# A change to a kernel

A Trainium2 kernel in raw Bass. Each change is traced through the code before it is run; then its result is given, and at the end why.

## The inputs

From the reference program:

~~~python
D_MODEL = 1024
BATCH = 1
SEQ = 256
DEPTH = 1
GRID_W = 64
CTX_LEN = 256
N_BRANCH = 3
D_BR = D_MODEL // 2
HY_ORDER = 2
HY_BANDS = 16
HY_POS_DIM = 1 + 2 * HY_BANDS
HY_FILTER_HID = 64
HY_DECAY_SLOW = 3.07
HY_DECAY_FAST = 15.35
FN_GROUPS = 4
FN_GROUP_W = D_BR // FN_GROUPS
ML_HEADS = 4
ML_HD = D_BR // ML_HEADS
ML_CHUNK = 128
ML_FGATE_LO = 3.0
ML_FGATE_HI = 6.0
P_HY = 3 * D_BR
P_FN = D_BR
P_ML = 4 * D_BR
P_MLG = 4 * ML_HEADS
P_GATE = N_BRANCH * D_MODEL
OFF_FN = P_HY
OFF_ML = OFF_FN + P_FN
OFF_MLG = OFF_ML + P_ML
OFF_GATE = OFF_MLG + P_MLG
P_TOT = OFF_GATE + P_GATE
MOE_GROUPS = 4
MOE_PER_GROUP = 4
MOE_EXPERTS = MOE_GROUPS * MOE_PER_GROUP
MOE_TOPK = 2
EXPERT_HID = D_MODEL // 4
EPS = 1e-6
DEPTH_2 = 2
HEAD_DIM = 64
D_MIX = D_MODEL
A_HEADS = (3 * D_MIX) // (8 * HEAD_DIM)
A_WIDTH = A_HEADS * HEAD_DIM
IDX_HEADS = 4
IDX_DIM = HEAD_DIM
DSA_TOPK_MAX = 256
B_HEADS = D_MIX // (4 * HEAD_DIM)
B_QK_DIM = HEAD_DIM // 2
B_WIDTH = B_HEADS * HEAD_DIM
def setup_inputs(seed=0):
    out = dict(first_inputs(seed))
    for name, value in second_inputs(seed + 1).items():
        if name != "x":
            out[name + "_2"] = value
    return out
def setup_inputs(seed=0):
    import zlib
    import numpy as np
    out = dict(_drawn_inputs(seed))
    spreads = {}
    factors = {'norm1_w': 3.059,
     'norm2_w': 5.322,
     'hy_f_freq': 3.845,
     'ml_conv_b': 8.0,
     'ml_norm_w': 5.69,
     'moe_rg_b': 8.0,
     'moe_re_b': 8.0,
     'diff_lambda_2': 3.7,
     'diff_subln_2': 8.0,
     'g_attn_2': 6.464,
     'g_ffn_2': 5.451,
     'g_final_2': 5.578}
    for name, (base, spread) in spreads.items():
        noise = np.random.default_rng([zlib.crc32(name.encode()), seed]).standard_normal(out[name].shape)
        drawn = base * np.exp(spread * noise) if base else spread * noise
        out[name] = __import__('jax').numpy.asarray(drawn.astype(out[name].dtype))
    for name, factor in factors.items():
        out[name] = (out[name] * factor).astype(out[name].dtype)
    return out
~~~

## The kernel

This version passes the check below. Parts that the changes do not touch are left out, as marked.

~~~python
import math
from contextlib import ExitStack
import concourse.bass as bass
import numpy as np
from concourse import mybir
F32 = mybir.dt.float32
I32 = mybir.dt.int32
ALU = mybir.AluOpType
ACT = mybir.ActivationFunctionType
AX = mybir.AxisListType
P = 128
T = 256
NT = T // P
D = 1024
KD = D // P
# ... lines 16 to 27 left out
A_H, B_H, C_H, HD = 6, 4, 6, 64
# ... lines 29 to 31 left out
EPS, SUB_EPS = 1e-6, 1e-5
# ... lines 33 to 66 left out
    for name, src, at, n in COLS:
# ... lines 68 to 138 left out
MERGE_ORDER = (2, 1, 0)
# ... lines 140 to 152 left out
def half_done(sem, p, half):
    name = PASSES[p]
    if half and name not in ("k", "v"):
        return sem("units_used"), USED["in1"][IN1_UNIT[name]]
    return sem("half_mm"), sum(1 + (PASSES[i] in ("k", "v")) for i in range(p)) + 1 + half
# ... lines 158 to 215 left out
for _i, (_n, _j) in enumerate(RELEASES):
# ... lines 217 to 228 left out
R_PJ, R_FM, R_SM, R_PT, R_IX, R_SEL, R_ROT = 0, 5512, 10376, 12424, 13448, 13960, 14480
R_SG, R_AT = 0, 512
R_MG, R_MA, R_MT, R_YA, R_HE, R_SE, R_ST, R_YE, R_IOTA, R_MW, R_YB, R_ROW = 0, 2048, 4096, 6144, 8192, 9728, 9920, 10944, 11968, 12096, 12288, 14400
FM_COLS = (0, 128, 256, 384, 320, 512, 640, 768, 704, 836, 964, 1092, 1220, 1604, 1732, 1860, 1988, 2116, 2244)
FM_QA, FM_KA, FM_QI, FM_KI, FM_QB, FM_KB, FM_QC, FM_KC = 0, (3, 4), 5, (7, 8), 9, 11, 13, 16
NFM = len(FM_COLS)
TURNS = {"index": (5, 9), "B": (9, 13), "A": (0, 4), "A_last": (4, 5), "C0": (13, 15), "C1": (15, 17), "C2": (17, 19)}
TURN_BANK = {"index": 4, "B": 4, "A": 6, "A_last": 7, "C0": 2, "C1": 2, "C2": 2}
def turned_count(l, name):
    return len(TURNS) * l + list(TURNS).index(name) + 1
# ... lines 239 to 244 stand in the diff
PAIRS, TILE = {4: (0, 2, 1, 3), 2: (0, 1)}, {4: 1, 2: 2}
LAM_INIT = [0.8 - 0.6 * math.exp(-0.3 * l) for l in range(2)]
def build(nc, A, blob_in, out):
    with ExitStack() as ctx:
        def sb(name, shape, dt=F32):
            return ctx.enter_context(nc.sbuf_tensor(name, shape, dt))
        sems = {}
        def sem(name):
            if name not in sems:
                sems[name] = ctx.enter_context(nc.semaphore(name))
            return sems[name]
# ... lines 256 to 260 left out
        hT = sb("hT", [P, KD, T])
# ... lines 262 to 266 left out
        subln = sb("subln", [P, 2, HD])
        lamt = sb("lamt", [P, 8])
# ... lines 269 to 279 left out
        st = sb("st", [P, 16])
# ... lines 281 to 288 left out
        dn = sb("dn", [P, 16])
        posi = sb("posi", [P, NT], I32)
        posf = sb("posf", [P, NT])
        ang = rt[:, :, :].rearrange("p b n -> p (b n)")[:, 0:96].rearrange("p (a b n) -> p a b n", a=4, b=NT)
# ... lines 293 to 301 stand in the diff
        def const(name, n=P):
            o, w = CONST[name]
            return blob[0:n, o:o + w]
        def const2(name):
            return const(name).rearrange("p (b n) -> p b n", b=NT)
        def region(off, *shape):
            n = int(np.prod(shape))
            v = arena[:, off:off + n]
            if len(shape) == 1:
                return v
            names = "abcd"[:len(shape)]
# ... lines 313 to 318 stand in the diff
                                 for n, r in (("w1", 33), ("w2", 64), ("vec", 64), ("feats", 33)))
        fa, fb, fc, fd = (region(R_FT + 256 * i, T)[0:64] for i in range(4))
        fw3 = grow[0:64, :, :].rearrange("p a n -> p (a n)")
        wmlg = grow[:, 1, 768:1024].rearrange("p (k n) -> p k n", k=KD)
# ... lines 323 to 335 left out
        xn2 = xn[:, :].rearrange("p (b n) -> p b n", b=NT)
        hTc = late[:, :].rearrange("p (k n) -> p k n", k=KD)
        all_ps = ps[:, :, :].rearrange("p b n -> p (b n)")
# ... lines 339 to 342 left out
        cells = ring[:, :, :].rearrange("p s n -> p (s n)").rearrange("p (c n) -> p c n", c=NCELL)
        DMA2 = 32
        used = sem("units_used")
# ... lines 346 to 351 stand in the diff
            return arena[:, at_:at_ + DBR]
        def sq(b, o, ri):
            at_ = R_SQ + o * 2048 + b * 1024 + ri * DBR
# ... lines 355 to 359 left out
        def _(sp):
# ... lines 361 to 365 left out
            def columns(s, src, width, of=ring, ready=full):
                dst = of[:, s, 0:KD * width].rearrange("p (k n) -> p k n", k=KD)
                for a, b in ((0, 3), (3, 6), (6, 8)):
                    sp.dma_start(dst[:, a:b, :], src[a * P:b * P, :].rearrange("(k p) n -> p k n", p=P)).then_inc(ready[s], 16)
            def chunk(s, wg, wu, wd):
                for i, w in enumerate((wg, wu)):
# ... lines 372 to 375 left out
            def straight(name, j):
# ... lines 377 to 380 left out
                elif name == "ada1":
                    columns(s, A["w_ada_2"][0, :, h], 512, quads, quad_full)
                elif name == "ada2":
                    columns(s, A["w_ada_2"][1, :, h], 512)
                elif name == "in1":
# ... lines 386 to 397 left out
            def gate_and_branch(s, j):
                k, half = MERGE_ORDER[j // 2], j % 2
                src = A["w_in"][0, :, GATE0 + (2 * k + half) * 512:GATE0 + (2 * k + half + 1) * 512]
                dst = ring[:, s, 0:4096].rearrange("p (k n) -> p k n", k=KD)
# ... lines 402 to 412 left out
            def gate_up_cell(name, step, k):
# ... lines 414 to 417 left out
                for i, (w1, w2) in enumerate(((g1, g2), (u1, u2))):
                    dst = cells[:, cell, i * width:(i + 1) * width]
# ... lines 420 to 422 left out
                    else:
                        sp.dma_start(dst, w2[job, rows, base:base + width]).then_inc(cell_full[cell], 16)
            def down_cell(name, step, m):
# ... lines 426 to 428 left out
                dst = cells[:, cell, :].rearrange("p (r n) -> p r n", r=2)
                base = 1024 * c
                for r in range(2):
# ... lines 432 to 435 left out
                    sp.dma_start(dst[:, r, :], src).then_inc(cell_full[cell], 16)
# ... lines 437 to 451 left out
            for b in range(NT):
                sp.wait_ge(sem("y_final"), b + 1)
                sp.dma_start(out[0, b * P:(b + 1) * P, :], xn2[:, b, :]).then_inc(sem("stored"), 16)
            sp.wait_ge(sem("stored"), 16 * NT)
        @block.gpsimd
        def _(pool):
# ... lines 458 to 463 left out
            pool.dma_start(rowv[:, :], A["b_in"][0, ML0 + 2 * DBR:MLG0].partition_broadcast(P)).then_inc(sem("rows_in"), 16)
            pool.dma_start(mlnw[:, :], A["ml_norm_w"][0].partition_broadcast(P)).then_inc(sem("rows_in"), 16)
            pool.dma_start(rb1[:, 0:4], A["moe_rg_b"][0].partition_broadcast(P)).then_inc(sem("rows_in"), 16)
            pool.dma_start(rb1[:, 4:20], A["moe_re_b"][0].partition_broadcast(P)).then_inc(sem("rows_in"), 16)
            pool.dma_start(rw[:, :, 0:4], A["moe_rg_w"][0].rearrange("(k p) n -> p k n", p=P)).then_inc(sem("rows_in"), 16)
            pool.dma_start(rw[:, :, 4:20], A["moe_re_w"][0].rearrange("(k p) n -> p k n", p=P)).then_inc(sem("rows_in"), 16)
            pool.dma_start(subln[:, :, :].rearrange("p a b -> p (a b)"),
                           A["diff_subln_2"].rearrange("a b -> (a b)").partition_broadcast(P)).then_inc(sem("rows_in"), 16)
            pool.dma_start(posi[:, :], A["positions_2"][0].rearrange("(b p) -> p b", p=P), allow_slow_non_contiguous=True).then_inc(sem("rows_in"), 16)
# ... lines 473 to 480 left out
            for i, name in enumerate(("moe1", "moe2")):
# ... lines 482 to 485 left out
                with pool.Else():
                    pool.wait_ge(sem(f"{name}_index"), 1)
                    pool.wait_ge(sem(f"{name}_stored"), 16 * (MOE_JOBS[name] - 1))
                    for t_ in range(picked[name]):
                        for b in range(NT):
                            dst = region((R_YA, R_YB)[t_], NT, D)[:, b, :]
# ... lines 492 to 496 left out
        def _(pe):
# ... lines 498 to 617 left out
            def piece(p, i):
# ... lines 619 to 621 left out
                src, half = source(p), i // 2
# ... lines 623 to 876 left out
            branch_of(8)
            gates_of(10)
            branch_of(9)
# ... lines 880 to 892 stand in the diff
                            last.then_inc(used, 1)
                    if b == 0:
                        last.then_inc(sem("first_rows_mm"), 1)
            def chunk_mm(s, n, first, last_, src=hT, cols=T, base=4, between=None):
# ... lines 897 to 908 left out
                for hb in range(2):
                    pe.wait_ge(sem("act_ready"), n + 1 + hb)
                    for b in range(cols // P):
                        for half in range(2):
                            o = 4096 + hb * 1024 + half * 512
                            m_ = mm(ps[:, base + 2 * b + half, :], region(R_AT, 2, T)[:, hb, b * P:(b + 1) * P],
# ... lines 915 to 918 left out
            def moe_mm(name, i):
# ... lines 920 to 925 left out
                for b in range(NT):
                    for s_ in range(b + 1):
# ... lines 928 to 972 left out
                def spread(p):
                    b, half = divmod(p, 2)
# ... lines 975 to 1052 left out
            def router(name, i):
                for r in range(2):
                    pe.wait_ge(sem("hT_high" if r else "hT_low"), 2 * TRS.index(name) + 2)
                    for g in range(4):
                        last = mm(ps[32 * g:32 * g + 32, 3, 0:T], rw[:, 4 * r + g, :], hT[:, 4 * r + g, :], start=r == 0, stop=r == 1)
# ... lines 1058 to 1064 left out
            out_proj("out1", macc)
            turn("x2")
            router("x2", 0)
            moe_mm("moe1", 0)
            for l in range(2):
# ... lines 1070 to 1076 stand in the diff
                    w, entry = IN2_COLS[j][1], PLAN[f"in2_{l}"][0][j]
                    if b == 0 and ks[0] == 0:
                        unit(entry)
                        if j >= 2:
                            pe.wait_ge(sem("pj_in"), 6 * l + j - 1)
                    for k in ks:
                        if j == 0 and b == 0:
                            hT_part(f"a{l}", k)
                        last = mm(ps[:, 2 * (j % 2) + b, 0:w], hT[:, k, b * P:(b + 1) * P], w512(entry[0], k, 0, w, w),
                                  start=k == 0, stop=k == KD - 1)
                    if b and ks[-1] == KD - 1:
                        last.then_inc(used, 1)
                whole, first, second = range(KD), range(KD // 2), range(KD // 2, KD)
                def turn_heads(name):
                    i0, i1 = TURNS[name]
                    for i in range(i0, i1):
                        for b in range(NT):
                            o = (i - i0) * T + b * P
                            last = nc.tensor.transpose(ps[:, TURN_BANK[name] + o // 512, o % 512:o % 512 + P],
                                                       pj[:, b, FM_COLS[i]:FM_COLS[i] + P], ident)
                    last.then_inc(sem("fm_mm"), 1)
                def heads_turned(name):
                    pe.wait_ge(sem("fm_in"), turned_count(l, name))
                def index_scores():
                    heads_turned("index")
                    for qb in range(NT):
                        ns = (qb + 1) * P
                        for h in range(4):
                            p0 = 64 * (h % 2)
                            last = mm(ps[:, 4 + 2 * qb + h % 2, (h // 2) * T:(h // 2) * T + ns],
                                      fm[p0:p0 + 64, FM_QI + h // 2, qb * P:(qb + 1) * P], fm[p0:p0 + 64, FM_KI[h % 2], 0:ns],
                                      start=True, stop=True)
                        last.then_inc(sem("ix_mm"), 1)
                def scores(j):
                    br, h0, n, qb = JOBS[j]
                    ns = (qb + 1) * P
                    if j:
                        pe.wait_ge(sem("masked"), jobs0 + (j if j <= 4 else j - 1))
                    for k in range(n):
                        if br == "B":
                            tile = k
                            q_, k_ = one_head[h0 // 4][:, k, :], fm[:, FM_KB + h0 // 4, :]
                        else:
                            i, tile = PAIRS[n][k], TILE[n] * k
                            h = h0 + i
                            rows = slice(64 * (h % 2), 64 * (h % 2) + 64)
                            q_ = fm[rows, (FM_QA if br == "A" else FM_QC) + h // 2, :]
                            k_ = fm[rows, FM_KA[h % 2] if br == "A" else FM_KC + h // 2, :]
                        last = mm(ps[:, SCORE_BANK[j] + tile // 2, (tile % 2) * T:(tile % 2) * T + ns],
                                  q_[:, qb * P:(qb + 1) * P], k_[:, 0:ns], start=True, stop=True)
                    last.then_inc(sem("s_mm"), 1)
                def probs_turn(j):
                    br, h0, n, qb = JOBS[j]
                    if br == "B":
                        pe.wait_ge(sem("probs"), 4 * l + j + 1)
                    else:
                        pe.wait_ge(sem("exped"), jobs0 + j + 1)
                    if j == 4:
# ... lines 1135 to 1141 stand in the diff
                def values(j):
                    br, h0, n, qb = JOBS[j]
                    pe.wait_ge(sem("pt_in"), jobs0 + j + 1)
                    if j:
                        pe.wait_ge(sem("o_in"), jobs0 + j)
                    for i in range(n // 2 if br == "B" else n):
                        v_ = {"A": O_VA, "B": O_VB + (h0 // 2 + i) * HD, "C": O_VC + (h0 + PAIRS[n][i]) * HD}[br]
                        for sbk in range(qb + 1):
                            last = mm(ps[:, OUT_BANK[j], i * HD:(i + 1) * HD], pt[:, i, sbk, :], pj[:, sbk, v_:v_ + HD],
                                      start=sbk == 0, stop=sbk == qb)
                    last.then_inc(sem("o_mm"), 1)
# ... lines 1153 to 1158 left out
                turn_heads("index")
# ... lines 1160 to 1166 left out
                turn_heads("B")
                project(3, 1, first)
                heads_turned("B")
                pe.wait_ge(sem("qb_masked"), l + 1)
                scores(0)
                project(3, 1, second)
                scores(1)
                project(4, 0, first)
                pe.wait_ge(sem("roped"), 4 * l + 3)
                turn_heads("A")
                project(4, 0, second)
                heads_turned("A")
                turn_heads("A_last")
                probs_turn(0)
                scores(2)
                project(4, 1, first)
                heads_turned("A_last")
                values(0)
                probs_turn(1)
                scores(3)
                project(4, 1, second)
                values(1)
                project(5, 0, whole)
                probs_turn(2)
                scores(4)
                project(5, 1, whole)
                values(2)
# ... lines 1194 to 1220 stand in the diff
                        ada(2, c, 2)
                        s = unit(entry)
                        chunk_mm(s, 2 * c + 2, c == 0, c == NCH - 1, between=(lambda: ada(2, NA - 1, 2)) if c == NCH - 1 else None)
            pe.wait_ge(sem("rw2_in"), 16)
# ... lines 1225 to 1227 left out
        def _(act):
            ac = nc.scalar.activation
            def sqrt_of(i, width, src, dst):
                act.wait_ge(sem("ms"), i)
                ac(dst, src, ACT.Sqrt).then_inc(sem("std"), 1)
            def row_std(src, b, at, scale=1.0):
                ac(region(R_MA, D), src[:, b, :], ACT.Square, scale=scale, accum_out=st[:, at + b:at + b + 1])
                act.drain()
                ac(st[:, at + 2 + b:at + 3 + b], st[:, at + b:at + b + 1], ACT.Sqrt, scale=1.0 / D, bias=const("eps")
                   ).then_inc(sem("row_std"), 1)
            def block_stds(c, again=False):
                ac(warm[:, :], const("ones")[:, 0:1], ACT.Sqrt)
                for b in range(NT):
                    act.wait_ge(sem("block_in"), NT * c + b + 1)
                    row_std(x, b, 0)
                    if again:
                        act.wait_ge(sem("row_scaled"), b + 1)
                        row_std(xn2, b, 8, st[:, 4 + b:5 + b])
# ... lines 1246 to 1253 left out
            def turned(n, dst, gain, shift, bank=4):
                act.wait_ge(sem("turned"), 2 * n)
                for k in range(KD // 2, KD):
                    last = ac(dst[:, k, :], ps[:, bank + k // 2, (k % 2) * T:(k % 2 + 1) * T], ACT.Identity,
                              bias=shift[:, k:k + 1], scale=gain[:, k:k + 1])
                    if k % 2:
                        last.then_inc(sem("hT_high"), 1)
            def strip_in(i):
# ... lines 1262 to 1264 left out
                ac(quads[:, s, 4096:4608], ps[:, 2, :], ACT.Copy).then_inc(sem("strip_in"), 1)
# ... lines 1266 to 1282 left out
            for b in range(NT):
                ac(region(R_EXP + 2048 * b, 2048), region(R_DEC, 2048), ACT.Exp, scale=const("tneg")[:, b:b + 1]).then_inc(sem("decay"), 1)
# ... lines 1285 to 1290 left out
            def z_in(name, half):
                p = PASSES.index(name)
                act.wait_ge(*half_done(sem, p, half))
                dst, b0 = targets[name]
# ... lines 1295 to 1297 left out
            def spectrum_in(i):
                o, ri = ((1, 0), (1, 1), (0, 0), (0, 1))[i]
                act.wait_ge(sem("spectra_mm"), i + 1)
                ac(kf[:, o, ri, :], ps[:, 6:8, :].rearrange("p b n -> p (b n)"), ACT.Copy).then_inc(sem("spectra_in"), 1)
            def ml_exp(j):
                act.wait_ge(sem("ml_w"), j + 1)
                w = xn[:, (j % 2) * 1024:(j % 2 + 1) * 1024]
                ac(w, w, ACT.Exp).then_inc(sem("ml_exp"), 1)
# ... lines 1306 to 1319 left out
            ac(srow, ps[:, 6:8, :].rearrange("p b n -> p (b n)"), ACT.Copy).then_inc(sem("filter_rows_in"), 1)
# ... lines 1321 to 1344 left out
            ac(gm, gm, ACT.Ln, bias=1.0).then_inc(sem("function_done"), 1)
            strip_in(15)
            act.wait_ge(sem("ml_cols_mm"), 1)
            ac(en[:, :].rearrange("p (b d h) -> p b d h", b=NT, d=2),
               ps[:, 4, 0:128].rearrange("p (b d x) -> p b d x", b=NT, d=2)[:, :, :, 0:NH], ACT.Exp, scale=-1.0).then_inc(sem("ml_cols"), 1)
# ... lines 1350 to 1361 left out
            def gate_sigmoid(n):
                k, half = MERGE_ORDER[n // 4], (n // 2) % 2
# ... lines 1364 to 1366 left out
                for i in range(2):
                    last = ac(sgm[:, n % 2, i, :], ps[:, 2 * (n % 2), i * T:(i + 1) * T], ACT.Sigmoid,
                              bias=col("bg", k * 8 + half * 4 + 2 * (n % 2) + i))
                last.then_inc(sem("mg_sig"), 1)
            def hyena_rows(o):
                act.wait_ge(sem("hy_t"), o + 1)
                ac(vt, ps[:, 4:6, :], ACT.Copy).then_inc(sem("hy_rows"), 1)
            act.wait_ge(sem("fnet_mm"), 1)
            ac(xn[:, :], all_ps[:, 2048:4096], ACT.Copy).then_inc(sem("fnet_in"), 1)
            gate_sigmoid(0)
            act.wait_ge(sem("fnet_mm"), 2)
            ac(z[:, ZFN:ZFN + 4, :], ps[:, 4:6, :].rearrange("p b (a n) -> p (b a) n", a=2), ACT.Copy).then_inc(sem("fnet_in"), 1)
            gate_sigmoid(1)
            act.wait_ge(sem("ml_t"), 1)
            ac(z[:, ZQ:ZQ + 4, :], ps[:, 6:8, :].rearrange("p b (a n) -> p (b a) n", a=2), ACT.Copy).then_inc(sem("ml_yT"), 1)
# ... lines 1382 to 1388 left out
            ac(lamt[:, 0:4], lamt[:, 0:4], ACT.Exp).then_inc(sem("function_done"), 1)
# ... lines 1390 to 1397 left out
            def moe_silu(name, i):
# ... lines 1399 to 1404 left out
                def he_in(j, x0):
                    act.wait_ge(sem(f"{name}_gathered"), j + 1)
                    for k in range(KD // 2, KD):
                        last = ac(he[:, j % 2, k, :], ps[:, x0 + k // 4, (k % 4) * CAP:(k % 4 + 1) * CAP], ACT.Identity,
                                  bias=mod[:, 24 + k:25 + k], scale=ga[:, 8 + k:9 + k])
# ... lines 1410 to 1441 left out
                def large_rows(rounds, s):
                    act.wait_ge(used, rounds * units + dn[s][-1][3])
                    for t_ in range(8):
                        for q in range(4):
                            last = ac(xn2[32 * (t_ % 4):32 * (t_ % 4) + 32, t_ // 4, q * 256:(q + 1) * 256],
                                      ps[32 * q:32 * q + 32, t_ // 2, (t_ % 2) * 256:(t_ % 2 + 1) * 256], ACT.Copy)
# ... lines 1448 to 1465 left out
            def router_in(i):
                act.wait_ge(sem("router_mm"), 2 * i + 1)
                ac(scores_of, ps[:, 3, 0:T], ACT.Copy).then_inc(sem("router_rows"), 1)
            act.wait_ge(sem("consts_in"), 16)
            block_stds(0)
            turned(3, hT, ga[:, 8:16], mod[:, 24:32])
            router_in(0)
            act.wait_ge(sem("rt_max"), 1)
            for b in range(NT):
                ac(rt[:, b, 24:28], rt[:, b, 0:4], ACT.Exp, bias=rt[:, b, 28:29], accum_out=rt[:, b, 29:30])
            ac(rt[:, :, 31:32], rt[:, :, 30:31], ACT.Exp).then_inc(sem("rt_exp"), 1)
            moe_silu("moe1", 0)
# ... lines 1478 to 1485 stand in the diff
                    c, w = IN2_COLS[j]
                    act.wait_ge(used, USED[f"in2_{l}"][j])
                    bank = 2 * (j % 2)
                    ac(region(R_PJ, NT, D_IN)[:, :, c:c + w], ps[:, bank:bank + 2, 0:w], ACT.Copy).then_inc(sem("pj_in"), 1)
                def heads_in(name):
                    i0, i1 = TURNS[name]
                    act.wait_ge(sem("fm_mm"), turned_count(l, name))
                    at = TURN_BANK[name] * 512
                    ac(region(R_FM, NFM * T)[:, i0 * T:i1 * T], all_ps[:, at:at + (i1 - i0) * T], ACT.Copy).then_inc(sem("fm_in"), 1)
                def exps(j):
                    _, _, n, qb = JOBS[j]
# ... lines 1497 to 1504 stand in the diff
                    heads = n // 2 if br == "B" else n
                    act.wait_ge(sem("pt_mm"), jobs0 + j + 1)
                    dst, src_ = pt[:, 0:heads * 2 * P], all_ps[:, 3072:3072 + heads * 2 * P]
                    if qb == 0:
                        dst, src_ = (t.rearrange("p (h s n) -> p h s n", s=2, n=P)[:, :, 0, :] for t in (dst, src_))
                    ac(dst, src_, ACT.Copy).then_inc(sem("pt_in"), 1)
                project_in(0)
                heads_in("index")
                project_in(1)
                for qb in range(NT):
# ... lines 1515 to 1517 left out
                    ns = (qb + 1) * P
                    src = ps[:, 4 + 2 * qb:6 + 2 * qb, :].rearrange("p b (a n) -> p (b a) n", a=2)
                    ac(region(R_SM, 4, T)[:, :, 0:ns], src[:, :, 0:ns], ACT.Relu).then_inc(sem("ix_in"), 1)
                project_in(2)
                heads_in("B")
                exps(0)
                project_in(3)
                heads_in("A")
                exps(1)
                heads_in("A_last")
                probs_in(0)
                exps(2)
                probs_in(1)
                project_in(4)
                exps(3)
# ... lines 1533 to 1549 stand in the diff
                    for c in range(NCH):
                        chunk_silu(2 * c + 2)
                    block_stds(3)
            router_in(1)
            act.wait_ge(sem("rt_max"), 2)
            ac(rt[:, :, 31:32], rt[:, :, 30:31], ACT.Exp).then_inc(sem("rt_exp"), 1)
# ... lines 1556 to 1558 left out
        def _(dve):
            v = nc.vector
            fence = dve.drain
            def bc(ap, *shape):
                return ap.to_broadcast(list(shape))
            def reduce_angle(r, a, k):
                v.tensor_scalar(k, a, 1.0 / (2 * math.pi), ROUND, ALU.mult, ALU.add)
                fence()
                v.tensor_scalar(k, k, ROUND, None, ALU.subtract)
# ... lines 1568 to 1588 left out
            def mod_in(a, u0, u1, bank):
                dve.wait_ge(used, USED[f"ada{a}"][u1 - 1])
                v.tensor_copy(modn[:, 4 * u0:4 * u1], ps[:, bank, 4 * u0:4 * u1]).then_inc(sem("mod_in"), 1)
            v.memset(cstrip[:, :, :], 0.0).then_inc(sem("cstrip_zero"), 1)
            v.memset(dn[:, :], 0.0).then_inc(sem("act_ready"), 2)
            def rstd(i, src):
# ... lines 1595 to 1597 left out
                v.tensor_scalar(st[:, 0:2], st[:, 0:2], 1.0 / D, EPS, ALU.mult, ALU.add).then_inc(sem("ms"), 1)
# ... lines 1599 to 1601 left out
            def norm_rows(i, src):
                rstd(i, src)
                for b in range(NT):
                    v.tensor_scalar(xn2[:, b, :], src[:, b, :], st[:, 4 + b:5 + b], None, ALU.mult).then_inc(sem("normed"), 1)
# ... lines 1606 to 1613 left out
            def block_rows(count, b):
# ... lines 1615 to 1617 left out
                v.tensor_scalar(xn2[:, b, :], x[:, b, :], st[:, 4 + b:5 + b], None, ALU.mult).then_inc(sem("normed"), 1)
# ... lines 1619 to 1629 left out
            v.tensor_scalar(st[:, 0:2], st[:, 0:2], 1.0 / D, EPS, ALU.mult, ALU.add).then_inc(sem("ms"), 1)
# ... lines 1631 to 1634 left out
            for b in range(NT):
                v.tensor_scalar(xn2[:, b, :], x[:, b, :], st[:, 4 + b:5 + b], None, ALU.mult).then_inc(sem("normed"), 1)
            for i, (b, o) in enumerate((b, o) for b in range(NT) for o in range(2)):
                bank = (0, 4, 6, 0)[i]
# ... lines 1639 to 1690 left out
            def o_in(b):
# ... lines 1692 to 1732 left out
            dve.wait_ge(sem("rows_in"), 16 * N_ROWS_IN)
# ... lines 1734 to 1806 left out
            for j in range(8):
# ... lines 1808 to 1813 left out
                v.tensor_tensor(w, w, all_ps[:, 3072:4096], ALU.mult).then_inc(sem("ml_p"), 1)
# ... lines 1815 to 1834 left out
            v.tensor_scalar(st[:, 0:8], st[:, 0:8], 1.0 / P, EPS, ALU.mult, ALU.add).then_inc(sem("ms"), 1)
# ... lines 1836 to 1846 left out
            def merge(n):
                half = (n // 2) % 2
# ... lines 1849 to 1861 left out
            def hyena_products(o):
# ... lines 1863 to 1873 left out
                v.tensor_tensor(yy[:, 1, :], yy[:, 1, :], flat_vt, ALU.subtract).then_inc(sem("hy_y"), 1)
# ... lines 1875 to 1907 left out
            v.tensor_copy(grow[:, :, :].rearrange("p a n -> p (a n)"), all_ps[:, 2048:4096]).then_inc(sem("gaterow_in"), 1)
# ... lines 1909 to 1933 left out
            def gate_rows(a):
# ... lines 1935 to 1939 left out
                v.tensor_copy(grow[:, :, :].rearrange("p a n -> p (a n)"), all_ps[:, 2048:4096]).then_inc(sem("gaterow_in"), 1)
# ... lines 1941 to 1945 left out
            def out_add(stage, i, count):
                dve.wait_ge(sem("first_rows_mm"), i)
                add_gated(0, 0, D, all_ps[:, 0:D], 0).then_inc(sem("block_in"), 1)
                block_rows(count, 0)
                for half in range(2):
                    dve.wait_ge(used, USED[stage][half])
# ... lines 1952 to 1987 left out
            def router1():
# ... lines 1989 to 2005 left out
                v.tensor_tensor(both(30, 1), both(33, 1), both(32, 1), ALU.subtract).then_inc(sem("rt_max"), 1)
# ... lines 2007 to 2015 left out
            def router2():
# ... lines 2017 to 2021 left out
                v.tensor_tensor(both(30, 1), both(33, 1), both(32, 1), ALU.subtract).then_inc(sem("rt_max"), 1)
# ... lines 2023 to 2032 left out
            def moe_act(name, i, between):
# ... lines 2034 to 2044 left out
                yb = region(R_YB, NT, D)
# ... lines 2046 to 2141 left out
                def rows_in():
                    dve.wait_ge(sem(f"{name}_rows"), 16 * NT * picked[name])
                    for b in range(NT):
                        v.tensor_scalar(ya[:, b, :], ya[:, b, :], roww[:, b:b + 1], None, ALU.mult)
                    fence()
                    for b in range(NT):
                        v.scalar_tensor_tensor(ya[:, b, :], yb[:, b, :], roww[:, 2 + b:3 + b], ya[:, b, :], ALU.mult, ALU.add)
                    fence()
                    for b in range(NT):
                        add_gated(b, 0, D, ya[:, b, :], 1)
                    fence()
# ... lines 2153 to 2198 left out
            def first_scaled(b):
# ... lines 2200 to 2202 left out
                v.reciprocal(st[:, 4 + b:5 + b], st[:, 2 + b:3 + b]).then_inc(sem("row_scaled"), 1)
# ... lines 2204 to 2209 left out
            def last_rows(b):
# ... lines 2211 to 2213 left out
                v.tensor_scalar(xn2[:, b, :], xn2[:, b, :], st[:, 4 + b:5 + b], None, ALU.mult).then_inc(sem("y_final"), 1)
# ... lines 2215 to 2221 left out
            for b in range(NT):
# ... lines 2223 to 2227 left out
                v.tensor_scalar(xn2[:, b, :], x[:, b, :], st[:, 12 + b:13 + b], None, ALU.mult).then_inc(sem("normed"), 1)
            for l in range(2):
# ... lines 2230 to 2232 left out
                jobs0 = len(JOBS) * l
                def rotate(units, off, heads, w, half, f):
# ... lines 2235 to 2237 left out
                    c_, s_ = (bc(t[:, :, f:f + half].unsqueeze(2), P, NT, heads, half) for t in (cosn, sinn))
# ... lines 2239 to 2251 left out
                rel = region(R_SM, 4, T)
                buf = (region(R_SM + 4 * T, 2, T), region(R_IX, 2, T))
                sc = [[buf[qb][:, i, 0:(qb + 1) * P] for i in range(2)] for qb in range(NT)]
                tops = (top[:, :], rt[:, 0, 0:8])
                for qb in range(NT):
                    ns = (qb + 1) * P
                    dve.wait_ge(sem("ix_in"), NT * l + qb + 1)
                    v.tensor_scalar(sc[qb][0], rel[:, 0, 0:ns], wix[:, qb, 0:1], None, ALU.mult)
                    for h in range(1, 4):
                        fence()
                        last = v.scalar_tensor_tensor(sc[qb][0], rel[:, PAIRS[4][h], 0:ns], wix[:, qb, h:h + 1], sc[qb][0],
# ... lines 2263 to 2265 left out
                    v.tensor_tensor(sc[qb][0], sc[qb][0], causal[:, qb, 0:ns], ALU.add)
# ... lines 2267 to 2277 left out
                for qb in range(NT):
                    ns = (qb + 1) * P
                    v.tensor_tensor(sel[:, qb, 0:ns], sc[qb][1], causal[:, qb, 0:ns], ALU.add)
                fence()
                rotate(2, O_QB, 16, 32, 4, 8)
                dve.wait_ge(sem("fm_in"), turned_count(l, "B"))
                fm = region(R_FM, NFM, T)
                for i in range(2 * B_H):
# ... lines 2286 to 2328 stand in the diff
                    src = ps[:, OUT_BANK[j], 0:heads * HD].rearrange("p (h n) -> p h n", n=HD)
# ... lines 2330 to 2372 stand in the diff
                norm_columns(5 + 2 * l, hT, ga[:, 8:16], mod[:, 24:32])
                if l == 0:
                    for c in range(NCH):
                        chunk_act(2 * c + 2)
# ... lines 2377 to 2384 left out
                    add_gated(0, 0, D, all_ps[:, 2048:2048 + D], 1).then_inc(sem("block_in"), 1)
                    dve.wait_ge(used, USED["ff"][NCH - 1])
                    add_gated(1, 0, D, all_ps[:, 2048 + D:4096], 1).then_inc(sem("block_in"), 1)
# ... lines 2388 to 2417 left out
~~~

## The check

Each version is built for the chip and then run in the instruction-level simulator with its race detector on. The run must end, and the outputs must be finite and agree with the reference within bounds. A version can fail by a data race, a semaphore race, a deadlock, NaN or inf, wrong values, a read of memory that it has not written, or a refusal by the build. The simulator fills memory that was never written with NaN and refuses most reads of bytes that still belong to an earlier tile. The race detector takes semaphore waits and drains, with what follows from them, as order. Queue order serves between TensorE's matmuls and transposes, except in the row-tile case below; on another engine it does not order a compute instruction's write after an earlier compute instruction's read, whatever the distance. It also counts as data races, when nothing orders them, two engines on one PSUM bank and 32-partition quadrant, reads included; two matmuls from different row tiles of one tiling mode into one bank and quadrant; and two Pool instructions in which different Q7 cores both read or both write the same 16 partitions, the cores being counted from each operand's start partition. A wait on an engine's compute instruction covers its earlier compute instructions. Most reads of SBUF or PSUM bytes last written under another tensor's name are refused, padding included.

## Change 1, to the kernel above

~~~diff
--- before.py
+++ after.py
@@ -239,6 +239,9 @@
 JOBS = [(br, h0, n, qb) for br, h0, n in (("B", 0, 4), ("B", 4, 4), ("A", 0, 4), ("A", 4, 2), ("C", 0, 4), ("C", 4, 2))
         for qb in range(NT)]
 SCORE_BANK = [4 if j < 4 or j % 2 == 0 else 0 for j in range(len(JOBS))]
+SM_CELL = [0, 1, 2, 0, 1, 2, 3, 0, 1, 2, 3, 0]
+SM_AT = [R_SM, R_SM + 4 * T, R_FM + 5 * T, R_FM + 9 * T]
+SM_BEFORE = [max([i for i in range(j) if SM_CELL[i] == SM_CELL[j]], default=None) for j in range(len(JOBS))]
 OUT_BANK = [7 if j < 4 else 3 for j in range(len(JOBS))]
 RMS = ("x1", "ctx", "x2", "final1", "a0", "f0", "a1", "f1", "final2")
 TRS = ("x1", "ctx", "x2", "a0", "f0", "a1", "f1")
@@ -293,9 +296,6 @@
         lamj = rt[:, 1, 0:32]
         cosn = sb("cosn", [P, NT, 12])
         sinn = sb("sinn", [P, NT, 12])
-        amx = sb("amx", [P, 2, 4])
-        asum = sb("asum", [P, 2, 4])
-        ars = sb("ars", [P, 2, 8])
         top = sb("top", [P, 8])
         wix = sb("wix", [P, NT, 4])
         ps = ctx.enter_context(nc.psum_tensor("ps", [P, 8, 512], F32))
@@ -313,6 +313,7 @@
             return v.rearrange(f"p ({' '.join(names)}) -> p {' '.join(names)}", **dict(zip(names, shape)))
         def col(name, k, n=1):
             return colv[:, COL[name] + k:COL[name] + k + n]
+        amx, asum, ars = (region(R_ROT + 768 + 16 * i, 4, 4) for i in range(3))
         ident = const("ident")
         h_flat = hT[:, :, :].rearrange("p k n -> p (k n)")
         fw1, fw2, fcol, feats = (h_flat[0:r, FILTER[n][0]:FILTER[n][0] + FILTER[n][1]]
@@ -346,6 +347,8 @@
         DMA3 = 48
         N_ROWS_IN = 8
         scores_of = region(R_ST, T)
+        def sm_of(j):
+            return region(SM_AT[SM_CELL[j]], 4, T)
         one_head = [rowv[:, :].rearrange("p (h n) -> p h n", h=4), late[:, 0:D].rearrange("p (h n) -> p h n", h=4)]
         def pq(b, o, ri):
             at_ = R_PQ[b, o] + ri * DBR
@@ -880,13 +883,15 @@
             gates_of(11)
             branch_of(10)
             branch_of(11)
-            def out_proj(name, src):
+            def out_proj(name, src, ready=None):
                 slots_ = [0, 0]
                 for b in range(NT):
                     for half, entry in enumerate(PLAN[name][0]):
                         if b == 0:
                             slots_[half] = unit(entry)
                         for k in range(KD):
+                            if ready and b == 0 and half == 0:
+                                ready(k)
                             last = mm(ps[:, 2 * b + half, :], src[:, k, b * P:(b + 1) * P], w512(slots_[half], k),
                                       start=k == 0, stop=k == KD - 1)
                         if b:
@@ -1070,7 +1075,6 @@
                 turn(f"a{l}", 4 - 4 * l)
                 pj = region(R_PJ, NT, D_IN)
                 fm = region(R_FM, NFM, T)
-                sm = region(R_SM, 2, 4, T)
                 pt = region(R_PT, 4, NT, P)
                 jobs0 = len(JOBS) * l
                 def project(j, b, ks):
@@ -1135,7 +1139,7 @@
                         pe.wait_ge(sem("o_in"), jobs0 + j)
                     for i in range(n // 2 if br == "B" else n):
                         for sbk in range(qb + 1):
-                            src = sm[:, j % 2, 2 * i if br == "B" else i, sbk * P:(sbk + 1) * P]
+                            src = sm_of(j)[:, 2 * i if br == "B" else i, sbk * P:(sbk + 1) * P]
                             o = (i * 2 + sbk) * P
                             last = nc.tensor.transpose(ps[:, 6 + o // 512, o % 512:o % 512 + P], src, ident)
                     last.then_inc(sem("pt_mm"), 1)
@@ -1194,27 +1198,44 @@
                 probs_turn(3)
                 pe.wait_ge(sem("pj_in"), 6 * (l + 1))
                 scores(5)
-                values(3)
                 pe.wait_ge(sem("roped"), 4 * l + 4)
                 turn_heads("C0")
+                values(3)
+                scores(6)
+                heads_turned("C0")
+                turn_heads("C1")
+                def turn_rows(ks, bank):
+                    for i, k in enumerate(ks):
+                        for b in range(NT):
+                            last = nc.tensor.transpose(ps[:, bank, i * T + b * P:i * T + (b + 1) * P], xn2[:, b, k * P:(k + 1) * P], ident)
+                    last.then_inc(sem("y_t"), 1)
                 for j in range(4, len(JOBS)):
                     probs_turn(j)
-                    if j + 2 < len(JOBS):
-                        if j == 6:
-                            heads_turned("C2")
-                        scores(j + 2)
+                    if j + 3 < len(JOBS) and j != 5:
+                        scores(j + 3)
                     values(j)
-                    if j < 6:
-                        heads_turned(f"C{j - 4}")
-                        turn_heads(f"C{j - 3}")
+                    if j == 4:
+                        heads_turned("C1")
+                        turn_heads("C2")
+                    elif j == 5:
+                        heads_turned("C2")
+                        scores(8)
+                    elif j == 9:
+                        turn_rows((0, 1), 2)
+                    elif j == 10:
+                        pe.wait_ge(sem("yT"), 4 * l + 1)
+                        turn_rows((2,), 2)
                 pe.wait_ge(sem("y_rows"), l + 1)
-                for k in range(KD):
-                    for b in range(NT):
-                        last = nc.tensor.transpose(ps[:, 4 + k // 2, (k % 2) * T + b * P:(k % 2) * T + (b + 1) * P],
-                                                   xn2[:, b, k * P:(k + 1) * P], ident)
-                last.then_inc(sem("y_t"), 1)
-                pe.wait_ge(sem("yT"), l + 1)
-                out_proj(f"out2_{l}", hT)
+                turn_rows((3, 4), 4)
+                pe.wait_ge(sem("o_in"), jobs0 + len(JOBS))
+                turn_rows((5, 6), 5)
+                turn_rows((7,), 0)
+                def rows_turned(k):
+                    if k in (0, 2, 3, 7):
+                        pe.wait_ge(sem("yT"), 4 * l + {0: 1, 2: 2, 3: 3, 7: 4}[k])
+                    elif k == 5:
+                        pe.wait_ge(sem("yT_late"), l + 1)
+                out_proj(f"out2_{l}", hT, rows_turned)
                 turn(f"f{l}")
                 if l == 0:
                     for c, entry in enumerate(PLAN["ff"][0]):
@@ -1478,8 +1499,6 @@
             block_stds(1, again=True)
             for l in range(2):
                 turned(4 + 2 * l, hT, ga, mod, 4 - 4 * l)
-                fm = region(R_FM, NFM, T)
-                sm = region(R_SM, 2, 4, T)
                 pt = region(R_PT, 4 * NT * P)
                 jobs0 = len(JOBS) * l
                 def project_in(j):
@@ -1497,8 +1516,8 @@
                     ns = (qb + 1) * P
                     act.wait_ge(sem("row_max"), jobs0 + j + 1)
                     for i in range(n):
-                        last = ac(sm[:, j % 2, i, 0:ns], sm[:, j % 2, i, 0:ns], ACT.Exp, bias=amx[:, j % 2, i:i + 1],
-                                  accum_out=asum[:, j % 2, i:i + 1])
+                        last = ac(sm_of(j)[:, i, 0:ns], sm_of(j)[:, i, 0:ns], ACT.Exp, bias=amx[:, j % 4, i:i + 1],
+                                  accum_out=asum[:, j % 4, i:i + 1])
                     last.then_inc(sem("exped"), 1)
                 def probs_in(j):
                     br, h0, n, qb = JOBS[j]
@@ -1533,17 +1552,27 @@
                 probs_in(2)
                 project_in(5)
                 exps(4)
+                heads_in("C0")
                 probs_in(3)
-                heads_in("C0")
-                for j in range(4, len(JOBS)):
-                    if j + 1 < len(JOBS):
-                        exps(j + 1)
+                exps(5)
+                heads_in("C1")
+                probs_in(4)
+                exps(6)
+                heads_in("C2")
+                probs_in(5)
+                def rows_in(n, ks, bank):
+                    act.wait_ge(sem("y_t"), 5 * l + n)
+                    ac(hT[:, ks[0]:ks[-1] + 1, :], ps[:, bank, 0:len(ks) * T].rearrange("p (a n) -> p a n", n=T), ACT.Copy
+                       ).then_inc(sem("yT"), 1)
+                for j in range(6, len(JOBS) - 1):
+                    exps(j + 1)
                     probs_in(j)
-                    if j < 6:
-                        heads_in(f"C{j - 3}")
+                    if j == 9:
+                        rows_in(1, (0, 1), 2)
+                rows_in(2, (2,), 2)
                 sqrt_of(4 + l, 8, st[:, 0:8], st[:, 8:16])
-                act.wait_ge(sem("y_t"), l + 1)
-                ac(hT[:, :, :], ps[:, 4:8, :].rearrange("p b (a n) -> p (b a) n", a=2), ACT.Copy).then_inc(sem("yT"), 1)
+                rows_in(3, (3, 4), 4)
+                rows_in(5, (7,), 0)
                 block_stds(2 + 2 * l)
                 turned(5 + 2 * l, hT, ga[:, 8:16], mod[:, 24:32])
                 if l == 0:
@@ -2286,43 +2315,45 @@
                     last = v.tensor_scalar(one_head[i // 4][:, i % 4, :], fm[:, FM_QB + i // 4, :], const("quarter")[:, i % 4:i % 4 + 1],
                                            None, ALU.mult)
                 last.then_inc(sem("qb_masked"), 1)
-                sm = region(R_SM, 2, 4, T)
                 def mask_scores(j):
                     br, h0, n, qb = JOBS[j]
                     ns = (qb + 1) * P
                     dve.wait_ge(sem("s_mm"), len(JOBS) * l + j + 1)
-                    if j >= 2:
-                        dve.wait_ge(sem("pt_mm"), len(JOBS) * l + j - 1)
+                    if SM_BEFORE[j] is not None:
+                        dve.wait_ge(sem("pt_mm"), len(JOBS) * l + SM_BEFORE[j] + 1)
+                    sm = sm_of(j)
                     scale = float(32 if br == "B" else HD) ** -0.5
                     mask = (sel if br == "A" else causal)[:, qb, 0:ns]
                     bank = SCORE_BANK[j]
                     s_ = ps[:, bank:bank + 2, :].rearrange("p b (a n) -> p (b a) n", a=2)
                     s_ = s_[:, 0:n, 0:ns] if br == "B" or n == 4 else s_[:, 0:4:2, 0:ns]
-                    v.scalar_tensor_tensor(sm[:, j % 2, 0:n, 0:ns], s_, scale, bc(mask.unsqueeze(1), P, n, ns), ALU.mult, ALU.add
+                    v.scalar_tensor_tensor(sm[:, 0:n, 0:ns], s_, scale, bc(mask.unsqueeze(1), P, n, ns), ALU.mult, ALU.add
                                            ).then_inc(sem("masked"), 1)
                     fence()
-                    v.tensor_reduce(amx[:, j % 2, 0:n], sm[:, j % 2, 0:n, 0:ns], AX.X, ALU.max)
-                    fence()
-                    v.tensor_scalar(amx[:, j % 2, 0:n], amx[:, j % 2, 0:n], -1.0, None, ALU.mult).then_inc(sem("row_max"), 1)
+                    v.tensor_reduce(amx[:, j % 4, 0:n], sm[:, 0:n, 0:ns], AX.X, ALU.max)
+                    fence()
+                    v.tensor_scalar(amx[:, j % 4, 0:n], amx[:, j % 4, 0:n], -1.0, None, ALU.mult).then_inc(sem("row_max"), 1)
                 def probs(j):
                     br, h0, n, qb = JOBS[j]
-                    ns = (qb + 1) * P
+                    ns, sm = (qb + 1) * P, sm_of(j)
                     fence()
                     dve.wait_ge(sem("exped"), len(JOBS) * l + j + 1)
-                    last = v.reciprocal(ars[:, j % 2, 0:n], asum[:, j % 2, 0:n])
-                    if br == "B":
-                        fence()
-                        for i in range(0, n, 2):
-                            v.tensor_scalar(sm[:, j % 2, i + 1, 0:ns], sm[:, j % 2, i + 1, 0:ns], ars[:, j % 2, i + 1:i + 2],
-                                            lamt[:, 4 + l:5 + l], ALU.mult, ALU.mult)
-                        fence()
-                        for i in range(0, n, 2):
-                            last = v.scalar_tensor_tensor(sm[:, j % 2, i, 0:ns], sm[:, j % 2, i, 0:ns], ars[:, j % 2, i:i + 1],
-                                                          sm[:, j % 2, i + 1, 0:ns], ALU.mult, ALU.subtract)
-                        last.then_inc(sem("probs"), 1)
+                    v.reciprocal(ars[:, j % 4, 0:n], asum[:, j % 4, 0:n])
+                    fence()
+                    for i in range(0, n, 2):
+                        v.tensor_scalar(sm[:, i + 1, 0:ns], sm[:, i + 1, 0:ns], ars[:, j % 4, i + 1:i + 2],
+                                        lamt[:, 4 + l:5 + l], ALU.mult, ALU.mult)
+                    fence()
+                    for i in range(0, n, 2):
+                        last = v.scalar_tensor_tensor(sm[:, i, 0:ns], sm[:, i, 0:ns], ars[:, j % 4, i:i + 1],
+                                                      sm[:, i + 1, 0:ns], ALU.mult, ALU.subtract)
+                    last.then_inc(sem("probs"), 1)
                 def outputs_in(j):
                     br, h0, n, qb = JOBS[j]
                     dve.wait_ge(sem("o_mm"), len(JOBS) * l + j + 1)
+                    if br != "B":
+                        v.reciprocal(ars[:, j % 4, 0:n], asum[:, j % 4, 0:n])
+                        fence()
                     heads = n // 2 if br == "B" else n
                     c = {"A": h0 * HD, "B": A_H * HD + h0 // 2 * HD, "C": (A_H + B_H + h0) * HD}[br]
                     dst = xn2[:, qb, c:c + heads * HD].rearrange("p (h n) -> p h n", n=HD)
@@ -2330,43 +2361,57 @@
                     if br == "B":
                         last = v.tensor_copy(dst, src)
                     elif n == 2:
-                        last = v.tensor_tensor(dst, src, bc(ars[:, j % 2, 0:n].unsqueeze(2), P, n, HD), ALU.mult)
+                        last = v.tensor_tensor(dst, src, bc(ars[:, j % 4, 0:n].unsqueeze(2), P, n, HD), ALU.mult)
                     else:
                         last = v.tensor_tensor(dst.rearrange("p (a b) n -> p b a n", a=2), src.rearrange("p (b a) n -> p b a n", b=2),
-                                               bc(ars[:, j % 2, 0:4].rearrange("p (b a) -> p b a", b=2).unsqueeze(3), P, 2, 2, HD),
+                                               bc(ars[:, j % 4, 0:4].rearrange("p (b a) -> p b a", b=2).unsqueeze(3), P, 2, 2, HD),
                                                ALU.mult)
                     last.then_inc(sem("o_in"), 1)
                 mask_scores(0)
                 rotate(4, O_QA, A_H + 1, HD, 8, 0)
-                for j in range(len(JOBS)):
-                    if j + 1 < len(JOBS):
-                        mask_scores(j + 1)
+                yb = xn2[:, :, A_H * HD:(A_H + B_H) * HD]
+                def squares_of_differential():
+                    fence()
+                    sq2 = region(R_ROT, NT, B_H * HD)
+                    v.tensor_tensor(sq2, yb, yb, ALU.mult)
+                    fence()
+                    v.tensor_reduce(st[:, 0:8], region(R_ROT, 8, HD), AX.X, ALU.add)
+                    fence()
+                    v.tensor_scalar(st[:, 0:8], st[:, 0:8], 1.0 / HD, SUB_EPS, ALU.mult, ALU.add).then_inc(sem("ms"), 1)
+                    for b in range(NT):
+                        yb_ = yb[:, b, :].rearrange("p (h n) -> p h n", n=HD)
+                        v.scalar_tensor_tensor(yb_, yb_, 1.0 - LAM_INIT[l], bc(subln[:, l, :].unsqueeze(1), P, B_H, HD),
+                                               ALU.mult, ALU.mult)
+                    fence()
+                for j in range(4):
+                    mask_scores(j + 1)
                     if j == 2:
                         rotate(5, O_QC, 2 * C_H, HD, 8, 0)
                     probs(j)
                     if j:
                         outputs_in(j - 1)
-                outputs_in(len(JOBS) - 1)
-                fence()
-                yb = xn2[:, :, A_H * HD:(A_H + B_H) * HD]
-                sq2 = region(R_SM, NT, B_H * HD)
-                v.tensor_tensor(sq2, yb, yb, ALU.mult)
-                fence()
-                v.tensor_reduce(st[:, 0:8], region(R_SM, 8, HD), AX.X, ALU.add)
-                fence()
-                v.tensor_scalar(st[:, 0:8], st[:, 0:8], 1.0 / HD, SUB_EPS, ALU.mult, ALU.add).then_inc(sem("ms"), 1)
+                mask_scores(5)
+                for j in range(4, len(JOBS) - 1):
+                    if j + 2 < len(JOBS):
+                        mask_scores(j + 2)
+                    outputs_in(j - 1)
+                    if j == 5:
+                        squares_of_differential()
+                last_job = len(JOBS) - 1
+                heads, pt = JOBS[last_job][2], region(R_PT, 4 * NT * P)
+                dve.wait_ge(sem("pt_mm"), jobs0 + len(JOBS))
+                v.tensor_copy(pt[:, 0:heads * 2 * P], all_ps[:, 3072:3072 + heads * 2 * P]).then_inc(sem("pt_in"), 1)
+                outputs_in(last_job - 1)
                 dve.wait_ge(sem("std"), 4 + l)
                 v.reciprocal(st[:, 8:16], st[:, 8:16])
                 fence()
                 for b in range(NT):
                     yb_ = yb[:, b, :].rearrange("p (h n) -> p h n", n=HD)
-                    v.tensor_tensor(yb_, yb_, bc(st[:, 8 + 4 * b:12 + 4 * b].unsqueeze(2), P, B_H, HD), ALU.mult)
-                fence()
-                for b in range(NT):
-                    yb_ = yb[:, b, :].rearrange("p (h n) -> p h n", n=HD)
-                    last = v.scalar_tensor_tensor(yb_, yb_, 1.0 - LAM_INIT[l], bc(subln[:, l, :].unsqueeze(1), P, B_H, HD),
-                                                  ALU.mult, ALU.mult)
+                    last = v.tensor_tensor(yb_, yb_, bc(st[:, 8 + 4 * b:12 + 4 * b].unsqueeze(2), P, B_H, HD), ALU.mult)
                 last.then_inc(sem("y_rows"), 1)
+                outputs_in(last_job)
+                dve.wait_ge(sem("y_t"), 5 * l + 4)
+                v.tensor_copy(hT[:, 5:7, :], ps[:, 5, :].rearrange("p (a n) -> p a n", n=T)).then_inc(sem("yT_late"), 1)
                 if l == 0:
                     ada_sum(2, 0)
                 out_add(f"out2_{l}", 2 + 2 * l, 7 + 4 * l)
~~~

### Trace

1. Hunks in order.
- Tables `SM_CELL`, `SM_AT`, `SM_BEFORE`: four score cells, two in R_SM, two over fm blocks 5-8 and 9-12.
- `amx`, `asum`, `ars` move from own tensors to arena at R_ROT+768, 784, 800, index `j % 4`.
- `sm_of(j)` added.
- `out_proj` gains `ready(k)` for b 0, half 0.
- PE: `sm` dropped; `probs_turn` reads `sm_of(j)`.
- PE tail: scores run up to three jobs ahead; C turns move; `turn_rows` uses banks 2, 2, 4, 5, 0 and `y_t` five times a layer; `rows_turned` waits `yT` and `yT_late`.
- ACT: `exps` uses cells; new order of `heads_in`; `rows_in` 1, 2, 3, 5 write hT and raise `yT` four times a layer.
- DVE: `mask_scores` and `probs` on cells, `outputs_in` on index `j % 4`; `squares_of_differential` at j=5 with scratch at R_ROT; DVE copies the last pt and hT blocks 5-6.

2. Cells. R_FM=5512, so cell 2 spans 6792-7815 (blocks 5-8, the index heads) and cell 3 spans 7816-8839 (blocks 9-12, the B heads). Could `mask_scores(2)` overwrite index heads in use? It waits `s_mm` 3, and `scores(2)` follows `index_scores()` on PE. `mask_scores(6)` waits `s_mm` 7, after scores 0-3 read FM_KB; the C heads start at block 13. DVE's own reads of FM_QB precede `qb_masked`, which PE awaits before `scores(0)`. Closed for both.

3. Reuse. `SM_BEFORE` is None,None,None,0,1,2,None,3,4,5,6,7. `mask_scores(7)` waits `pt_mm` 4, the transpose that reads job 3's cell; `mask_scores(11)` waits 8. ACT's Exp on the old cell precedes that transpose through `exped` or `probs`. In layer 1 `heads_in("index")` rewrites blocks 5-8 after `fm_mm`, later on PE than all transposes of layer 0. Closed.

4. Small statistics. `amx` starts at 14480+768=15248 and `ars` ends at 15296. Rotation scratch: the lines are left out. The largest call has 2*12*8=192 values per product, so four of them end at 768, just below; the arena width is left out too. Slot reuse at distance four: `mask_scores(4)` waits `pt_mm` 2, hence job 0's exps are done. `ars` slot 0 is rewritten in `outputs_in(8)`, with fences in the masks after `outputs_in(4)` read it. Nothing printed goes wrong.

5. Is there a cycle among the pipelines? PE: `scores(5)`, C0 turn, `values(3)`, `scores(6)`. `values(3)` needs `pt_in` 4: ACT passes `exps(4)` (row_max 5, from `mask_scores(4)` ahead of `probs(3)`), `heads_in("C0")` (turned before `values(3)`), then `probs_in(3)`. DVE passes `mask_scores(5)` (s_mm 6), then `mask_scores(6)` (s_mm 7), needing `scores(6)`, whose wait is masked 5. `values(4)` needs `pt_in` 5, after `heads_in("C1")`, turned before it, and o_in 4 from `outputs_in(3)`. `scores(8)` follows `values(5)` and waits masked 7. Middle trip j=6: `probs_turn(6)` needs exped 7, `scores(9)` needs masked 8 from `mask_scores(7)`. Trip j=8 issues `scores(11)`, masked 10. No cycle.

6. Last jobs. At j=10 `values(10)` needs `pt_in` 11, from ACT's last loop trip; then `turn_rows((2,), 2)` waits `yT` 4l+1, raised by `rows_in(1)`, which waits y_t 5l+1 from j=9. Then `probs_turn(11)`, and `values(11)` needs `pt_in` 12 from the DVE copy and o_in 11 from `outputs_in(10)`, both ahead on DVE. Could the two engines raising `pt_in` be confused? `values(10)` waited 11 before `probs_turn(11)`, and DVE waits `pt_mm` 12, so ACT's eleven increments are ordered first. Closed.

7. Transposed rows. Blocks 0-1 are columns 0-255, A jobs 4 and 5; `values(9)` waited o_in 9, covering jobs through 8. Block 2 is jobs 6 and 7, covered by j=10. Blocks 3-4 are columns 384-639, the B heads, behind `y_rows`. Blocks 5-7 are C, behind o_in 12. Squares at j=5 come after `outputs_in(3)`; its in-place scale of yb is fenced from the products, and `st` is read by ACT only after `ms`. Sources hold.

8. Banks of the transposes. Bank 2: `rows_in(1)` reads it before the second use, by the `yT` wait. Bank 4: last read by DVE in `mask_scores(10)`, before `y_rows`. Bank 5: DVE reads it after y_t 5l+4; the next PE write there is not in `out_proj`, which uses `2 * b + half`, banks 0-3, and the k=5 wait on `yT_late` already lies within its first group. Bank 0 held `scores(11)`, read by `mask_scores(11)`, before o_in 12. So each transpose write is safe.

9. Is the read of bank 0 safe? `turn_rows((7,), 0)` writes ps[:, 0, 0:256] and raises y_t to 5l+5. ACT's `rows_in(5, (7,), 0)` waits that value and then reads bank 0. PE goes straight on to `out_proj`, whose first matmul (b=0, half=0, k=0) targets `ps[:, 2 * b + half, :]`, bank 0, all 512 columns, with start. The wait ahead of it is `rows_turned(0)`: yT >= 4l+1, reached by `rows_in(1)` back at j=9. k=2 asks 4l+2, k=3 asks 4l+3; only k=7 asks 4l+4, the increment carried by the read of bank 0.

10. Can another wait order it? `unit(entry)` stands before k=0; its body is left out, but its entries concern weight slots. For it to help it would have to follow ACT's read, whose only increment is `yT` 4l+4, and no printed line consumes that before k=7. The earlier `y_rows` and o_in waits come before the transpose itself. So the k=0 matmul and ACT's copy both touch bank 0 in all four quadrants, unordered. The PSUM page of the Trainium skill says a TensorE write and a ScalarE read on one bank and quadrant collide, whatever the columns. The accumulating matmuls k=0..6 would also replace the transposed block 7, so hT[:, 7, :] would be wrong too.

11. Remaining: `yT` totals 4 and `y_t` 5 a layer, matching every wait; for half 1 and b=1 all blocks are already awaited. The out1 call passes no `ready` and is unchanged.

12. Weighing: the unordered pair in bank 0 occurs in layer 0 on every schedule, since PE has no reason to stop there; no deadlock comes before it. Wrong values would be the consequence, but the race detector should report the PE write against the ACT read first. The forecast is a data race at the start of `out_proj("out2_0")`.

Verdict before the run: it fails with a data race (chance of passing: 5 in 100).

### Result

The version failed with a data race.

~~~text
PsumBankConflict: PSUM bank conflict (core 0): Activation READ(ps) and the earlier PE WRITE(ps) both use PSUM bank 0, partitions 0-31, and nothing orders them: the earlier instruction is PE instruction #2856 and engine Activation is only synchronized with PE instructions through #2851.
Prior Instruction I-7827 :  PE Matmult out=[dt.float32@ps_set:[[4096, 128], [1, 512]]] in=[dt.float32@ring_set+14336:[[18432, 128], [1, 512]], dt.float32@hT_set+1024:[[2048, 128], [1, 128]]] start_tensor_calc=False stop_tensor_calc=False tile_size=(128, 128) tile_position=(0, 0) 
Current Instruction I-21366 : ACT Activation wait:S[y_t]>=5 out=[dt.float32@hT_set+1792:[[2048, 128], [1, 256]]] in=[dt.float32@ps_set:[[4096, 128], [1, 256]], 0, 1, 0] func=ActivationFunctionType.Copy  update:S[yT]++1
~~~

## Trying a fix

Steps 9 and 10 found this: Matmult I-7827 is an early `out_proj` matmul into bank 0, and Activation I-21366, waiting `y_t`>=5, is `rows_in(5, (7,), 0)`. Bank 1 serves instead: its first `out_proj` matmul follows the k=7 wait.

~~~diff
--- before.py
+++ after.py
@@ -1230,5 +1230,5 @@
                 pe.wait_ge(sem("o_in"), jobs0 + len(JOBS))
                 turn_rows((5, 6), 5)
-                turn_rows((7,), 0)
+                turn_rows((7,), 1)
                 def rows_turned(k):
                     if k in (0, 2, 3, 7):
@@ -1573,5 +1573,5 @@
                 sqrt_of(4 + l, 8, st[:, 0:8], st[:, 8:16])
                 rows_in(3, (3, 4), 4)
-                rows_in(5, (7,), 0)
+                rows_in(5, (7,), 1)
                 block_stds(2 + 2 * l)
                 turned(5 + 2 * l, hT, ga[:, 8:16], mod[:, 24:32])
~~~

Bank 1 last held `scores(11)`, whose DVE read lies behind the o_in 12 wait. `out_proj` first writes bank 1 at b=0, half=1, after the k=7 wait for `yT` 4l+4, which the ACT read raises. The half-0 group stays in bank 0. Counts and order are unchanged, so no cycle arises. What remains is a fault in layer 1 or in left-out lines that the first stop hid. Chance of passing: 87 in 100.

The patched version passed the check.

The run confirms that bank 1 ends the conflict and that no second fault stops either layer in the simulator; the patched version was not run on a chip. The patch cures the fault: ACT's read and the half-0 group use different banks. It adds no wait and gives up no overlap. Asking for `yT` 4l+4 already at k=0 would also mend it, with more order than needed.

## Why change 1 failed

Two engines on one PSUM bank and quadrant must be ordered, reads included; the rule is in the stated check and on the PSUM page. Before the change the transposes filled banks 4 to 7, and PE waited for `yT` ahead of all of `out_proj`, which writes banks 0 to 3.

A chip would be exposed as well (not run): that page gives `PSUM_COLLISION` with wrong reads, and an early start matmul overwrites the transposed block.

The trace in hindsight. The forecast was right. Step 9 decided it, by matching each `yT` wait of `rows_turned` with the increment that carries the bank 0 read.

The message names the k=4 matmul where step 9 followed k=0; both lie in the unprotected part of the group, k=0 to 6.

Step 4 rested on left-out lines for the rotation scratch and arena width, and step 10 on the unseen body of `unit(entry)`. The result settles step 10: nothing ordered ACT's read against the k=4 matmul, so `unit(entry)`, which stands before k=0 on PE, did not either. The patched version differs only in the bank and passes, so under this check the conclusion of step 4 and the pipeline of steps 5 and 6 also hold.

To carry over. When one wait before a matmul group is split into per-k waits, check the PSUM banks as well as the operand: an earlier evacuation from the group's own output bank, in a quadrant that the group writes, must be ordered before its first matmul, not only before the k that consumes the data.
